# A change to a kernel

A Trainium2 kernel in raw Bass. Each change is traced through the code before it is run; then its result is given, and at the end why.

## The inputs

From the reference program:

~~~python
D_MODEL = 1024
BATCH = 1
SEQ = 256
DEPTH = 2
DEC_BATCH = 1
DEC_SEQ = 64
PAST_LEN = 512
CHUNK = 64
N_A_LAYERS = DEPTH // 2
N_B_LAYERS = DEPTH - N_A_LAYERS
N_DENSE = (DEPTH + 1) // 2
N_MOE = DEPTH // 2
GDN_HEADS = 8
GDN_DK = 128
GDN_DV = 128
GDN_QK_W = GDN_HEADS * GDN_DK
GDN_V_W = GDN_HEADS * GDN_DV
GDN_CONV_DIM = 2 * GDN_QK_W + GDN_V_W
GDN_IN_W = GDN_CONV_DIM + GDN_V_W + 2 * GDN_HEADS
CONV_W = 4
FOX_HEADS = 16
FOX_HEAD_DIM = D_MODEL // FOX_HEADS
FOX_W = FOX_HEADS * FOX_HEAD_DIM
KV_PROJ_W = 2 * FOX_W + FOX_HEADS
Q_BLOCK = 128
D_FF = 2816
N_EXPERTS = 8
TOP_K = 2
D_FF_EXPERT = 2816
NORM_EPS = 1e-6
kernel_name = "yoco_gdn_fox_stream_step"
~~~

The reference program's inputs, by name, type and shape:

~~~text
x_prompt: float32 [1, 256, 1024]
x_sample: float32 [1, 64, 1024]
c_prompt: float32 [1, 1024]
c_sample: float32 [1, 1024]
cache_k: float32 [1, 512, 16, 64]
cache_v: float32 [1, 512, 16, 64]
cache_logf: float32 [1, 512, 16]
state_delta: float32 [1, 1, 8, 128, 128]
state_conv: float32 [1, 1, 3, 3072]
ada_w: float32 [2, 1024, 6144]
ada_b: float32 [2, 6144]
pre_mix_g: float32 [2, 1024]
post_mix_g: float32 [2, 1024]
pre_ffn_g: float32 [2, 1024]
post_ffn_g: float32 [2, 1024]
gdn_w_in: float32 [1, 1024, 4112]
gdn_conv_w: float32 [1, 4, 3072]
gdn_a_log: float32 [1, 8]
gdn_dt_bias: float32 [1, 8]
gdn_o_gain: float32 [1, 128]
gdn_w_out: float32 [1, 1024, 1024]
kv_norm_g: float32 [1024]
kv_ada_w: float32 [1024, 2048]
kv_ada_b: float32 [2048]
kv_w: float32 [1024, 2064]
kv_b_f: float32 [16]
fox_w_q: float32 [1, 1024, 1024]
fox_w_o: float32 [1, 1024, 1024]
ffn_w_gate: float32 [1, 1024, 2816]
ffn_w_up: float32 [1, 1024, 2816]
ffn_w_down: float32 [1, 2816, 1024]
moe_router_w: float32 [1, 1024, 8]
moe_router_b: float32 [1, 8]
moe_w_gate: float32 [1, 8, 1024, 2816]
moe_w_up: float32 [1, 8, 1024, 2816]
moe_w_down: float32 [1, 8, 2816, 1024]
~~~

## The kernel

This version passes the check below. Parts that the changes do not touch are left out, as marked.

~~~python
import numpy as np
import concourse.bass as bass
import concourse.mybir as mybir
from concourse.alu_op_type import AluOpType as ALU
from contextlib import ExitStack
F32 = mybir.dt.float32
F32R = mybir.dt.float32r
I32 = mybir.dt.int32
U32 = mybir.dt.uint32
ACT = mybir.ActivationFunctionType
AX = mybir.AxisListType
P = 128
D = 1024
KT = D // P
TP, TS = 256, 64
T = TP + TS
# ... lines 17 to 19 left out
H, DK = 8, 128
# ... lines 21 to 31 left out
SPL = 3
# ... lines 33 to 35 left out
LOG_EXP = "natural_log_exp_and_others"
C_AT = 6
N_ADA = 6 * KT
ADA_GROUP = 8
# ... lines 40 to 44 left out
        self.sem, self.n = sem, 0
    def take(self, count):
        before = self.n
        self.n += count
        return before
class Serial:
    def __init__(self, sem):
        self.sem, self.n = sem, 0
# ... lines 53 to 86 left out
        _, name, k0, kts, c0, n = UP[j]
# ... lines 88 to 92 left out
    slabs, first = [], {}
    def cols(w, c0, n, kts=KT, k0=0):
# ... lines 95 to 126 left out
    before = {first["ffn_up"]: ADA_EARLY, first["kv_w"]: ADA_EARLY + 1}
# ... lines 128 to 140 left out
        self.slabs, self.first = slab_list(i)
# ... lines 142 to 153 left out
        self.eps = sb("eps", [P, 1])
        self.ones = sb("ones", [P, P])
# ... lines 156 to 165 left out
        self.ps = [ctx.enter_context(nc.psum_tensor(f"bank{b}", [P, 512], F32)) for b in range(8)]
# ... lines 167 to 176 left out
        self.sig = {n: Signal(self.sem(f"mix_{n}")) for n in ("scaled", "added", "squared", "summed", "part", "logs", "root", "coef",
                                                              "times", "by_act", "by_dve", "hi", "lo", "crossed", "grown", "old", "turned", "copied")}
# ... lines 179 to 209 left out
        kind, n = self.ring[p]
# ... lines 211 to 216 left out
        kind, n = self.ring[p]
# ... lines 218 to 239 left out
        words = self.used(n)
# ... lines 241 to 245 left out
        words = self.used(n)
# ... lines 247 to 258 left out
    def ada_load(self, sp, n):
        if n >= 2 * SPL:
            sp.wait_ge(self.ada_read, n - 2 * SPL + 1)
        sp.dma_start(self.ada_ring[n % (2 * SPL)], self.ada_src[n]).then_inc(self.ada_full[n % (2 * SPL)], 16)
# ... lines 263 to 279 left out
        for _ in range(min(count, self.ada_total - self.ada_done[eng])):
# ... lines 281 to 286 left out
    def ada_pe(self, pe, count=1):
        for g, j, n in self.ada_unit("pe", count):
            if j < ADA_GROUP:
                self.ada_arrived(pe, n)
                if j == 0 and g:
                    pe.wait_ge(self.ada_kept, g)
                block, half = divmod(j, 2)
                for q in range(KT // 2):
                    last = pe.matmul(self.ada_banks(g)[0][32 * q:32 * q + 32, :],
                                     self.c_pad[:, half * (KT // 2) + q, C_AT - 2 * block:C_AT - 2 * block + 32],
                                     self.ada_tile(n)[:, q, :], start=(j == 0), stop=(j == ADA_GROUP - 1))
                last.then_inc(self.ada_read, 1)
            else:
                pe.wait_ge(self.ada_copied, g + 1)
                for q in range(4):
                    last = pe.matmul(self.ada_banks(g)[1][:, 8 * q:8 * q + 8], self.ada_rows[:, q * P:(q + 1) * P], self.ada_sum[:],
                                     start=True, stop=True)
                last.then_inc(self.ada_turned, 1)
    def ada_act(self, act, count=1):
        for g, j, n in self.ada_unit("act", count):
            if j == ADA_GROUP:
                act.wait_ge(self.ada_read, n)
                act.activation(self.ada_rows[:], self.ada_banks(g)[0][:], ACT.Copy).then_inc(self.ada_copied, 1)
    def ada_dve(self, dve, count=1):
        for g, j, n in self.ada_unit("dve", count):
            if j == ADA_GROUP:
                dve.wait_ge(self.ada_turned, g + 1)
                tiles = slice(16 * ADA_ORDER[g], 16 * ADA_ORDER[g] + 16)
                mod = self.mod[:, tiles, :].rearrange("p (j q) s -> p q j s", q=4)
                bias = self.vec_a[:, tiles].rearrange("p (j q) -> p q j", q=4).unsqueeze(3).to_broadcast([P, 4, 4, 2])
                got = self.ada_banks(g)[1][:, 0:32].rearrange("p (q j s) -> p q j s", q=4, j=4)
                dve.tensor_tensor(mod, got, bias, ALU.add).then_inc(self.ada_kept, 1)
    def first_pe(self, pe, n):
        part, j = divmod(n, ADA_GROUP // 2)
        block, half = FIRST_BLOCKS[n // 2], n % 2
# ... lines 322 to 340 left out
        bias = self.vec_a[:, 0:16].rearrange("p (j q) -> p q j", q=4)[:, :, blocks].unsqueeze(3).to_broadcast([P, 4, 2, 2])
# ... lines 342 to 360 left out
def setup_phase(k):
    nc, i = k.nc, k.i
    x_tok = k.y_tok
    with nc.sbuf_tensor("row_squares", [P, D], F32) as row_squares, \
            nc.sbuf_tensor("rows_a", [112, P], F32) as rows_a, \
            nc.sbuf_tensor("rows_b", [89, P], F32) as rows_b, \
            nc.sbuf_tensor("conv_rows", [4 * QKV_T, 2, P], F32) as conv_rows, \
            nc.sbuf_tensor("block_masks", [P, 6, P], F32) as masks, \
            nc.sbuf_tensor("x_squares", [P, 3], F32) as ss, nc.sbuf_tensor("x_diag", [P, 3, P], F32) as diag, \
            nc.semaphore("rows_in") as rows_in, nc.semaphore("first_in") as first_in, nc.semaphore("x_root") as root, nc.semaphore("x_diag_ready") as diag_ready, \
            nc.semaphore("small_in") as small_in, nc.semaphore("const_ready") as const_ready, \
            nc.semaphore("turned") as turned, nc.semaphore("copied") as copied, \
            nc.semaphore("c_cleared") as cleared, nc.semaphore("c_ready") as cond_ready, nc.Block() as block:
        conds, first, loads, late = [], [], [], []
# ... lines 375 to 417 left out
        def _(sp):
            for n in range(ADA_GROUP // 2):
                k.ada_load(sp, n)
            k.load_through(sp, ADA_GROUP // 2)
# ... lines 422 to 533 left out
class Renewal:
    def __init__(self, k, gain, scale, shift, halves=True, residual=True, router=False):
        self.k, self.gain, self.scale, self.shift, self.hi, self.lo = k, gain, scale, shift, None, None
# ... lines 537 to 539 left out
        take = {n: s.take for n, s in k.sig.items()}
# ... lines 541 to 554 left out
        sig = self.k.sig
# ... lines 556 to 558 left out
            pe.wait_ge(sig["by_dve"].sem, self.by_dve0 + kt - self.n_act + 1)
    def timed(self, kt):
        return self.times0 + (kt + 1 if kt < 2 * self.one_by_one else kt // 2 + 1 + self.one_by_one)
    def scale_act(self, act, kt):
        k, sig = self.k, self.k.sig
        act.wait_ge(sig["times"].sem, self.timed(kt))
        for s, (c0, n) in enumerate(STREAMS):
            last = act.activation(k.yT[:, kt, c0:c0 + n], k.yT[:, kt, c0:c0 + n], ACT.Identity,
                                  scale=self.k_coef[:, kt, s:s + 1], bias=self.shift[:, kt, s:s + 1])
        last.then_inc(sig["by_act"].sem, 1)
    def scale_dve(self, dve, kt):
        k, sig = self.k, self.k.sig
# ... lines 571 to 574 left out
        last.then_inc(sig["by_dve"].sem, 1)
# ... lines 576 to 613 left out
        k, sig = self.k, self.k.sig
# ... lines 615 to 621 left out
                act.wait_ge(sig["by_dve"].sem, self.by_dve0 + kt - self.n_act + 1)
# ... lines 623 to 632 left out
        k, sig = self.k, self.k.sig
# ... lines 634 to 659 left out
def grown_by(k, eng, tiles):
    n = tiles.stop - tiles.start
    inv = k.squares[:, 2, :].unsqueeze(1).to_broadcast([P, n, T])
# ... lines 663 to 683 left out
def mixed_phase(k, n0, n_slabs, n_k, x_hi, x_lo, gate, gain, sums, renewal, row_out=None, modulation=False):
    nc, sig = k.nc, k.sig
# ... lines 686 to 688 left out
    take = {n: sig[n].take for n in sig}
    coef0, root0 = take["coef"](1), take["root"](2)
    squared0 = take["squared"](KT)
    summed0, crossed0, grown0, old0 = take["summed"](KT - 2), take["crossed"](KT + 1), take["grown"](KT - 1), take["old"](2 * KT - 1)
# ... lines 693 to 696 left out
    with nc.Block() as block:
        cross_sum, grown_sum, old_sum, cross = (sums[:, n, 0:T] for n in range(4))
        grown = (sums[:, 4, 0:T], sums[:, 5, 0:T])
        @block.sync
        def _(sp):
            if row_out is not None:
                sp.wait_ge(k.stores[0], k.n_store[0])
            last = k.at(n0 + n_slabs - 1)
            k.load_through(sp, last + (AHEAD + 2 if modulation else RAW))
            if row_out is not None:
                sp.wait_ge(sig["copied"].sem, copied0 + QKV_T // 4)
                for q in range(QKV_T // 4):
                    for s in range(2):
                        rows = slice(32 * (q % 4) + 3 * s, 32 * (q % 4) + 3 * s + 3)
                        k.store(sp, 0, k.o["conv"][s][0, 0][:, 512 * q:512 * q + 512], row_out[rows, q // 4, :])
            if modulation:
                k.load_through(sp, last + AHEAD + ADA_GROUP)
            if row_out is not None:
                sp.wait_ge(k.stores[0], k.n_store[0])
# ... lines 716 to 737 left out
            pe.wait_ge(sig["summed"].sem, summed0 + KT - 2)
            pe.matmul(sum_bank, k.ones[:], y_sum, start=True, stop=False)
            pe.wait_ge(sig["squared"].sem, squared0 + KT)
# ... lines 741 to 744 left out
            pe.wait_ge(sig["grown"].sem, grown0 + KT - 1)
# ... lines 746 to 756 left out
                    act.wait_ge(sig["summed"].sem, summed0 + t - 2)
                if t == 0:
                    act.wait_ge(sig["old"].sem, old0 + 2 * KT - 1)
                act.activation(y_sum if t == 0 else k.squares[:, t % 2, :], bank[:, 0:T], ACT.Square).then_inc(sig["squared"].sem, 1)
# ... lines 761 to 764 left out
                    act.wait_ge(sig["grown"].sem, grown0 + t - 2)
# ... lines 766 to 784 left out
            act.activation(r_y, r_y, ACT.Exp, scale=-0.5).then_inc(sig["root"].sem, 1)
            act.wait_ge(sig["crossed"].sem, crossed0 + KT + 1)
            run(act.activation(k.rstd, cross, ACT.Ln, scale=1.0 / D, bias=k.eps[:]))
            act.activation(k.rstd, k.rstd, ACT.Exp, scale=-0.5).then_inc(sig["root"].sem, 1)
# ... lines 789 to 793 left out
                    dve.wait_ge(sig["squared"].sem, squared0 + t + 1)
                    if t >= 2:
                        dve.wait_ge(sig["summed"].sem, summed0 + t - 1)
                    dve.tensor_tensor(y_sum, y_sum, k.squares[:, t % 2, :], ALU.add).then_inc(sig["summed"].sem, 1)
# ... lines 798 to 807 left out
                        dve.wait_ge(sig["grown"].sem, grown0 + t - 1)
                    dve.tensor_tensor(grown_sum, grown_sum, grown[t % 2], ALU.add).then_inc(sig["grown"].sem, 1)
# ... lines 810 to 827 left out
            dve.wait_ge(sig["root"].sem, root0 + 1)
# ... lines 829 to 861 left out
        for half, q in steps:
# ... lines 863 to 875 left out
def conv_phase(k, h32, h_hi, h_lo, qkv, z_silu, last_rows, lnb, g):
    nc, n0, n_slabs = k.nc, k.first["w_in"], 16
    scale, shift = k.mod_tiles(0, SC_M), k.mod_tiles(0, SH_M)
# ... lines 879 to 881 left out
    with nc.sbuf_tensor("xp", [P, 4, T + 6], F32) as xp, nc.sbuf_tensor("conv_acc", [P, 2, T + 3], F32) as acc, \
            nc.semaphore("z_ready") as z_ready, \
            nc.semaphore("xp_ready") as xp_ready, nc.semaphore("xp_ctx") as xp_ctx, nc.semaphore("conv_done") as conv_done, \
            nc.semaphore("conv_step") as conv_step, nc.semaphore("silu_done") as silu_done, \
            nc.semaphore("rows_kept") as rows_kept, nc.sbuf_tensor("gate_a", [P, 2, GC], F32) as ta, \
            nc.semaphore("ba_done") as ba_done, nc.semaphore("a_ready") as a_ready, nc.semaphore("exp_ready") as exp_ready, \
# ... lines 888 to 894 left out
        def _(sp):
            for n in range(n0 + 3, n0 + n_slabs):
                if n == n0 + RAW + 1:
                    for dst, src in k.late:
                        sp.dma_start(dst, src).then_inc(k.late_in, 16)
                k.load_through(sp, k.at(n))
# ... lines 901 to 941 left out
        def _(act):
# ... lines 943 to 966 left out
            for s in range(n_slabs):
# ... lines 968 to 977 left out
                if s == GATES_AT + 3:
# ... lines 979 to 984 left out
                    act.activation(ta[:].rearrange("p a j -> p (a j)"), ta[:].rearrange("p a j -> p (a j)"), ACT.Ln, bias=1.0).then_inc(exp_ready, 1)
# ... lines 986 to 1040 left out
        def _(pool):
            for t in range(QKV_T):
                if t >= 4:
                    pool.wait_ge(conv_done, t - 3)
                pool.memset(xp[:, t % 4, 0:3], 0.0)
                pool.tensor_copy(xp[:, t % 4, TP + 3:TP + 6], k.conv_cols[:, t, 4:7]).then_inc(xp_ctx, 1)
# ... lines 1047 to 1096 stand in the diff
    HALF = P // 2
    scratch = k.raw[:].rearrange("p a n -> p (a n)")
    def words(a, n):
        a = (a + SLAB * (k.slot(k.first["w_out"]) - k.first["w_out"])) % (RAW * SLAB)
        return scratch[:, a:a + n]
    with ExitStack() as mem:
        def sb(name, shape):
            return mem.enter_context(nc.sbuf_tensor(name, shape, F32))
# ... lines 1105 to 1113 left out
        inv = [words(6144 + 1024 * c, 1024).rearrange("p (h n) -> p h n", n=P) for c in range(2)]
# ... lines 1115 to 1118 left out
        gc_sum, nb_ready, gcol_exp, ug_ready, rows_done = (sem(n) for n in (
            "gc_sum", "nb_ready", "gcol_exp", "ug_ready", "rows_done"))
        et_exp, et_ready, eg_ready, tail_sum, tail_ready, gram_done = (sem(n) for n in (
            "et_exp", "et_ready", "eg_ready", "tail_sum", "tail_ready", "gram_done"))
        lt_done, diag_ready, at_done, y0_ready = (sem(n) for n in ("lt_done", "diag_ready", "at_done", "y0_ready"))
        v_turned, v_ready, k_turned, k_ready, x0_turned, x0_ready = (sem(n) for n in (
            "v_turned", "v_ready", "k_turned", "k_ready", "x0_turned", "x0_ready"))
        p_done, w_ready, xy_done, xy_ready = (sem(n) for n in ("p_done", "w_ready", "xy_done", "xy_ready"))
        join_done, join_ready = sem("join_done"), sem("join_ready")
        ks_done, r_ready, u_done, u_ready, s_done, s_ready, o_done = (sem(n) for n in (
# ... lines 1129 to 1134 stand in the diff
        logs, logs0 = sig["logs"].sem, sig["logs"].take(5)
        root, root0 = sig["root"].sem, sig["root"].take(5)
# ... lines 1137 to 1140 left out
        block = mem.enter_context(nc.Block())
        b = k.ps
        U = (0, 1, 2)
        S = 2
# ... lines 1145 to 1147 left out
        sq = (y_end, halves_of[0], halves_of[1], y_end, halves_of[0])
# ... lines 1149 to 1158 left out
        cols = (slice(0, P), slice(P, TP), slice(TP, T))
        lower, upper = slice(0, HALF), slice(HALF, P)
        both = (lower, upper)
        steps = [(n, u) for n in range(1, LEVELS + 1) for u in U]
        def q_of(u):
            return qkv[:, 0:H, cols[u]]
        def k_of(u):
            return qkv[:, H:2 * H, cols[u]]
        def v_of(u):
# ... lines 1168 to 1173 stand in the diff
            return bank[:].rearrange("p (h n) -> p h n", n=P)
        def eg_of(u):
# ... lines 1176 to 1183 left out
            return b[1 + j % 2]
        def xy_banks(j):
# ... lines 1186 to 1191 stand in the diff
            sp.wait_ge(join_done, 2)
            k.load_through(sp, k.at(n_out + 2))
            sp.wait_ge(join_done, 4)
            sp.wait_ge(xy_ready, len(steps))
            k.load_through(sp, k.at(n_out + 3))
            sp.wait_ge(s_ready, 2)
            k.store(sp, 0, o["delta"][1][0, 0].rearrange("h a e -> a h e"), last_state[1])
            sp.wait_ge(s_ready, 3)
            k.store(sp, 0, o["delta"][0][0, 0].rearrange("h a e -> a h e"), last_state[0])
        @block.tensor
        def _(pe):
            def rows(u):
# ... lines 1204 to 1206 left out
                if u < S:
                    for half in range(2):
                        last = pe.matmul(b[1 + half][:], k.ones[:], ug[:, 512 * half:512 * half + 512], start=True, stop=True)
                else:
                    for part, rs in enumerate(both):
                        pe.matmul(b[2][rs, 0:256], k.ones[rs, 0:HALF], ug[rs, 256 * part:256 * part + 256], start=True, stop=False)
# ... lines 1213 to 1220 stand in the diff
                if u < S:
                    for h in range(H):
                        for rs in both:
                            pe.matmul(by64(b[3])[rs, h, :], key[:, h, rs], key[:, h, rs], start=True, stop=True)
                    for h in range(H):
                        pe.matmul(by64(b[4])[lower, h, :], key[:, h, lower], key[:, h, upper], start=True, stop=True)
# ... lines 1227 to 1250 left out
            def turn_x(u):
                pe.wait_ge(y0_ready, u + 1)
# ... lines 1253 to 1259 stand in the diff
                last.then_inc(x0_turned, 1)
            def product(j):
# ... lines 1262 to 1296 left out
            def join(c):
# ... lines 1298 to 1300 left out
                for h in range(H):
                    last = pe.matmul(bank[lower, h, :], w[c][upper, h, :], inv[c][upper, h, HALF:P], start=True, stop=True)
# ... lines 1303 to 1305 left out
                    last = pe.matmul(by128(banks[h // 4])[:, h % 4, :], lhs[:, h, :], rhs[:, h, :], start=True, stop=True)
                return last
# ... lines 1308 to 1330 stand in the diff
            pe.wait_ge(x0_ready, 3)
            for h in range(H):
                rs, j = part_of(h)
                last = pe.matmul(by128(b[7])[rs, j, :], k_of(S)[:, h, :], state[1][:, h, :], start=True, stop=True)
# ... lines 1335 to 1337 left out
            for j in range(len(steps)):
                update(j)
                k.ada_pe(pe, 1)
# ... lines 1341 to 1356 left out
            pe.wait_ge(cleared, 2)
            pe.wait_ge(join_ready, 3)
            per_head((b[3], b[4]), inv[0], v_tok[0]).then_inc(u_done, 1)
# ... lines 1360 to 1378 left out
            per_head((b[1], b[7]), inv[1], v_tok[1]).then_inc(u_done, 1)
            def norm_sum(n):
                pe.wait_ge(squared, squared0 + n + 1)
                pe.wait_ge(gated, gated0 + min(n, 2) + 1)
                if n >= 3:
                    pe.wait_ge(logs, logs0 + n - 1)
                pe.matmul(sum_bank[n][:], k.ones[:], sq[n], start=True, stop=True).then_inc(summed, 1)
# ... lines 1386 to 1406 left out
        def _(dve):
# ... lines 1408 to 1441 left out
            def decayed(u):
                dve.wait_ge(gram_done, u + 1)
                dve.wait_ge((et_ready, et_exp)[u == S], u + 1)
                e = et_of(u)
                if u < S:
                    for rs in both:
                        dve.scalar_tensor_tensor(lt[u][rs, :, :], by64(b[3])[rs, :, :], -1.0, e[rs, :, rs], ALU.mult, ALU.mult)
                    dve.scalar_tensor_tensor(l_off[u], by64(b[4])[lower, :, :], -1.0, e[lower, :, upper], ALU.mult, ALU.mult).then_inc(lt_done, 1)
# ... lines 1450 to 1460 left out
            def first(u):
                dve.wait_ge(diag_ready, u + 1)
                nh = heads_of[u]
                dve.tensor_tensor(y[u], lt[u], k.masks[:, 0, :].unsqueeze(1).to_broadcast([P, nh, HALF]), ALU.mult).then_inc(y0_ready, 1)
            def keys(u):
# ... lines 1466 to 1472 left out
                else:
                    last = dve.tensor_tensor(k_tail[u][:], by128(b[3]), tail[:, u, 0:4].unsqueeze(2).to_broadcast([P, 4, DK]), ALU.mult)
# ... lines 1475 to 1480 left out
            def add_state(s, u, old, new):
                for h in range(H):
# ... lines 1483 to 1501 stand in the diff
            run(dve.tensor_scalar(gcol[:], gcol[:], -1.0, None, ALU.mult))
            k.ada_dve(dve, 8)
            for j, (n, u) in enumerate(steps):
# ... lines 1505 to 1508 left out
                dve.tensor_tensor(w[u], by64(p_bank(j), nh), k.masks[:, n, :].unsqueeze(1).to_broadcast([P, nh, HALF]), ALU.mult).then_inc(w_ready, 1)
# ... lines 1510 to 1523 left out
            def gate(n):
                dve.wait_ge(squared, squared0 + n + 1)
                dve.scalar_tensor_tensor(piece(oT, n), shaped(from_bank[n][:], n), k.vec_b[:, 72:73], piece(z_silu, n), ALU.mult,
                                         ALU.mult).then_inc(gated, 1)
            def normed(n):
                dve.wait_ge(root, root0 + n + 1)
# ... lines 1530 to 1552 left out
            normed(3)
            normed(4)
            low(3)
# ... lines 1556 to 1564 stand in the diff
                if u < S:
                    pool.wait_ge(et_exp, u + 1)
                    pool.affine_select(out=et_of(u), in_=et_of(u), compare_op=ALU.is_ge, fill=0.0, base=0, pattern=[[0, H], [1, P]],
                                       channel_multiplier=-1).then_inc(et_ready, 1)
                pool.wait_ge(et_ready, min(u + 1, 2))
                pool.wait_ge(lt_done, u + 1)
                for n, rs in enumerate(both):
                    last = pool.affine_select(out=lt[u], in_=lt[u], compare_op=ALU.not_equal, fill=1.0, base=-HALF * n,
                                              pattern=[[0, heads_of[u]], [-1, HALF]], channel_multiplier=1)
# ... lines 1574 to 1579 stand in the diff
                act.wait_ge(rows_done, u + 1)
                act.wait_ge(nb_ready, 1)
                if u:
                    act.wait_ge(at_done, u)
                e, banks = et_of(u), (b[1], b[2])
                if u < S:
                    act.wait_ge(diff_done, u + 1)
                    last = act.activation(e, e, ACT.Exp)
# ... lines 1588 to 1598 left out
                act.activation(tail[:, u, 0:heads_of[u]], tail[:, u, 0:heads_of[u]], ACT.Exp).then_inc(tail_ready, 1)
# ... lines 1600 to 1605 left out
                act.wait_ge(x0_turned, u + 1)
                act.activation(x[u], by64(b[7], heads_of[u]), ACT.Copy).then_inc(x0_ready, 1)
            def rows_out(u, banks):
# ... lines 1609 to 1622 stand in the diff
            values(2)
            first(2)
            k.ada_act(act, 8)
            for j, (n, u) in enumerate(steps):
                k.ada_act(act, 1)
# ... lines 1628 to 1637 left out
                if j == len(steps) - 1:
                    for c in range(2):
                        act.wait_ge(join_done, c + 1)
                        act.activation(w[c][upper, :, :], by64((b[7], b[2])[c])[upper, :, :], ACT.Copy).then_inc(join_ready, 1)
                    k.ada_act(act, 1)
                    k.ada_act(act, 5)
                    for c in range(2):
                        act.wait_ge(join_done, c + 3)
                        act.activation(inv[c][lower, :, HALF:P], by64((b[1], b[7])[c])[lower, :, :], ACT.Copy).then_inc(join_ready, 1)
# ... lines 1647 to 1651 left out
            def square(n):
                act.wait_ge(o_done, (1, 2, 2, 3, 4)[n])
                act.activation(sq[n], from_bank[n][:], ACT.Square).then_inc(squared, 1)
            def invert(n):
                act.wait_ge(summed, summed0 + n + 1)
                act.activation(inverse[n], sum_bank[n][:], ACT.Ln, scale=1.0 / DK, bias=k.eps[:]).then_inc(logs, 1)
                act.wait_ge(logs, logs0 + n + 1)
                act.activation(inverse[n], inverse[n], ACT.Exp, scale=-0.5).then_inc(root, 1)
# ... lines 1660 to 1662 left out
            act.wait_ge(k.ada_read, ADA_EARLY * ADA_GROUP)
# ... lines 1664 to 1682 left out
def copy_phase(k, n0, n_slabs, n_k, x_hi, x_lo, dst, scale=1.0, renewal=None, rows=None, caches=None, modulation=False):
# ... lines 1684 to 1689 left out
        def _(sp):
            if caches is not None:
                caches.sp(sp)
            if rows is not None:
                rows.far_bias.load(sp, 0, 2, rows.far_bias.first)
            k.load_through(sp, k.at(n0 + n_slabs - 1) + RAW)
            if rows is not None:
                rows.sp(sp)
        @block.tensor
        def _(pe):
            def bank_free(tile):
                if tile >= 6:
                    pe.wait_ge(emptied, emptied0 + tile - 5)
                if rows is not None:
                    rows.values.bank_free(pe, tile)
            if modulation:
                k.ada_pe(pe, 1)
            dense_tiles(k, pe, n0, n_slabs, n_k, x_hi, x_lo, k.ps[0:6], bank_free,
                        None if renewal is None else (lambda kt: renewal.high_ready(pe, kt), lambda kt: renewal.ready(pe, kt)),
                        aside=modulated(k, pe) if modulation else rows.turns(pe) if rows is not None else None)
        @block.scalar
        def _(act):
            def finish(group):
                act.wait_ge(k.split_read, n0 + (group + 1) * len(n_k))
                for t in (2 * group, 2 * group + 1):
                    act.activation(dst[:, t, :], k.ps[t % 6][:, 0:T], ACT.Copy, scale=scale).then_inc(emptied, 1)
            if renewal is not None:
                renewal.act(act)
            k.ahead_hi(act, n0 + AHEAD - 1)
            if rows is not None:
                rows.values.keep(act, KT - 2)
                rows.values.keep(act, KT - 1)
            for s in range(n_slabs):
                if s >= 1 and s % len(n_k) == 0:
                    finish(s // len(n_k) - 1)
                k.ahead_hi(act, n0 + s + AHEAD)
                if s == 0 and modulation:
                    k.ada_act(act, ADA_GROUP + 1)
            finish(groups - 1)
        @block.gpsimd
        def _(pool):
            if caches is not None:
                renewal.ready(pool, KT - 1)
                caches.pool(pool)
        @block.vector
        def _(dve):
            if renewal is not None:
                renewal.dve(dve)
            for s in range(n_slabs):
                if rows is not None and s == 1:
                    rows.dve(dve, 2)
                    rows.dve(dve, 3)
                k.ahead_lo(dve, n0 + s + AHEAD)
                if s == 2 and modulation:
                    k.ada_dve(dve, ADA_GROUP + 1)
                if rows is not None and s < 2:
                    rows.dve(dve, 4 * s)
                    rows.dve(dve, 4 * s + 1)
def ffn_up_phase(k, h_hi, h_lo, a_hi, a_lo, renewal):
    nc, n0, n_slabs = k.nc, k.first["ffn_up"], FT
    with nc.sbuf_tensor("gate_silu", [P, 2, T], F32) as gs, \
            nc.semaphore("gate_ready") as gate_ready, nc.semaphore("a_ready") as a_ready, \
            nc.semaphore("a_hi_ready") as hi_ready, nc.semaphore("a_lo_ready") as lo_ready, nc.Block() as block:
        a32 = (k.rstd, k.y_flat[:, KT * T:KT * T + T])
        @block.sync
        def _(sp):
            k.load_through(sp, k.at(n0 + n_slabs - 1) + RAW)
        @block.tensor
        def _(pe):
            def bank_free(tile):
                if tile >= 6:
                    pe.wait_ge(a_ready, (tile - 6) // 2 + 1)
            k.ada_pe(pe, 1)
            dense_tiles(k, pe, n0, n_slabs, [KT], h_hi, h_lo, k.ps[0:6], bank_free,
                        (lambda kt: renewal.high_ready(pe, kt), lambda kt: renewal.ready(pe, kt)), aside=modulated(k, pe))
        @block.scalar
        def _(act):
            def silu(f):
                act.wait_ge(k.split_read, n0 + f + 1)
                if f >= 2:
                    act.wait_ge(a_ready, f - 1)
                act.activation(gs[:, f % 2, :], k.ps[2 * f % 6][:, 0:T], ACT.Silu).then_inc(gate_ready, 1)
            def high(f):
                act.wait_ge(a_ready, f + 1)
                act.activation(a_hi[:, f, :], a32[f % 2], ACT.Copy).then_inc(hi_ready, 1)
            renewal.act(act)
            k.ahead_hi(act, n0 + AHEAD - 1)
            for s in range(n_slabs):
                if s >= 1:
                    silu(s - 1)
                k.ahead_hi(act, n0 + s + AHEAD)
                if s == 0:
                    k.ada_act(act, ADA_GROUP + 1)
                if s >= 1:
                    high(s - 1)
            silu(n_slabs - 1)
            high(n_slabs - 1)
        @block.vector
        def _(dve):
            def product(f):
                dve.wait_ge(gate_ready, f + 1)
                if f >= 2:
                    dve.wait_ge(lo_ready, f - 1)
                dve.tensor_tensor(a32[f % 2], k.ps[(2 * f + 1) % 6][:, 0:T], gs[:, f % 2, :],
                                  ALU.mult).then_inc(a_ready, 1)
            def low(f):
                dve.wait_ge(hi_ready, f + 1)
                dve.tensor_tensor(a_lo[:, f, :], a32[f % 2], a_hi[:, f, :], ALU.subtract).then_inc(lo_ready, 1)
            renewal.dve(dve)
            k.ahead_lo(dve, n0 + AHEAD - 1)
            for s in range(n_slabs):
                if s >= 1:
                    product(s - 1)
                k.ahead_lo(dve, n0 + s + AHEAD)
                if s == 2:
                    k.ada_dve(dve, ADA_GROUP + 1)
                if s >= 1:
                    low(s - 1)
            product(n_slabs - 1)
            low(n_slabs - 1)
def value_phase(k, h_hi, h_lo, h32, v_new, logf, past_logf, neg_rows, neg_far, past_k, k_past_t, caches_in, query, turns):
    nc, n0, n_slabs = k.nc, k.first["kv_w2"], 4
    with nc.sbuf_tensor("lf_t", [P, 3, FH], F32) as lt, \
            nc.semaphore("lf_done") as lf_done, nc.semaphore("lf_pre") as pre, nc.semaphore("lf_ln") as ln_ready, \
            nc.semaphore("lf_ready") as ready, nc.semaphore("sums_done") as sums_done, nc.semaphore("sums_kept") as sums_kept, \
# ... lines 1815 to 1817 left out
        rows_done, rows_done0, rows_kept, rows_kept0 = k.sig["grown"].sem, k.sig["grown"].take(1), k.sig["old"].sem, k.sig["old"].take(1)
# ... lines 1819 to 1828 left out
        def _(sp):
            k.load_through(sp, k.at(n0 + n_slabs - 1) + RAW)
            sp.wait_ge(ready, 1)
            k.store(sp, 0, k.o["logf"][0][0].rearrange("(t p) h -> p t h", p=P), logf[:, 0:2, :])
            k.store(sp, 0, k.o["logf"][1][0], logf[0:TS, 2, :])
            sp.wait_ge(sums_kept, 1)
            sp.dma_start(neg_far, neg_rows[0:FH, TP:TP + PAST]).then_inc(caches_in, 16)
# ... lines 1836 to 1924 left out
        def _(pool):
            pool.wait_ge(turns.turned, turns.turned0 + 2 * n_slabs - 2)
            pool.memset(v_new[TS:P, 2, 3 * 256:D], 0.0)
# ... lines 1928 to 1967 left out
        self.first, self.rest = first, rest
# ... lines 1969 to 1986 left out
            *((k.sig[name].sem, k.sig[name].take(KT)) for name in ("squared", "summed", "crossed")))
# ... lines 1988 to 1992 left out
    def take(self, act, j, bank):
        prompt, sample = self.by_column[j]
        if 2 <= j < KT - 2:
            act.wait_ge(self.turned, self.turned0 + j - 1)
        act.activation(prompt, bank[:, 0:TP], ACT.Copy)
        act.activation(sample, bank[:, TP:T], ACT.Copy).then_inc(self.taken, 1)
# ... lines 1999 to 2019 left out
        t, half = divmod(n, 2)
# ... lines 2021 to 2027 left out
        t, half = divmod(n, 2)
# ... lines 2029 to 2032 left out
        at = {(0, 2 * KT - 1): (0, 1), (1, 3): (2,), (1, 6): (3,), (1, 12): (4,), (1, 2 * KT - 1): (5,)}
# ... lines 2034 to 2052 left out
C_NEW = 6 * P
C_PAST = C_NEW + TS
SCORES = C_PAST + PAST
T_PAST, T_NEW = 6 * P, 6 * P + PAST
def attention_phase(k, qT, k_new, k_past, v_new, v_past, caches_in, neg_rows, far_bias, mask, o_hi, o_lo, slots, cleared_in, n_next):
    nc = k.nc
    with ExitStack() as mem:
# ... lines 2060 to 2068 left out
        high_copied, out_copied, cleared, early_high = sem("out_hi"), sem("out_copied"), sem("cleared"), sem("early_high")
        far_scored, far_freed = k.sig["scaled"].sem, k.sig["added"].sem
        far_scored0, far_freed0 = k.sig["scaled"].take(FPAIRS), k.sig["added"].take(FPAIRS)
        block = mem.enter_context(nc.Block())
# ... lines 2073 to 2075 left out
        pieces = ((0, P), (3 * P, 4 * P), (P, 3 * P), (4 * P, 6 * P), (C_NEW, SCORES))
# ... lines 2077 to 2079 left out
        def _(sp):
            sp.wait_ge(caches_in, 80)
            sp.dma_start(v_past[:], k.i["cache_v"][0].rearrange("(t p) h d -> p t (h d)", p=P)).then_inc(caches_in, 16)
            sp.wait_ge(far_bias.rest, 32)
            sp.wait_ge(zeroed, 1)
            sp.dma_start(slots.rearrange("(n p) d -> p n d", p=P),
                         zero[:].unsqueeze(1).to_broadcast([P, NE * SLOTS // P, D])).then_inc(cleared_in, 16)
            sp.wait_ge(cleared_in, 48)
        @block.gpsimd
        def _(pool):
            pool.memset(zero[:], 0.0).then_inc(zeroed, 1)
# ... lines 2091 to 2167 left out
                def take(out, scores, bias, so_far, lowest):
                    return dve.tensor_tensor_reduce(out, scores, bias, -1.0, so_far, ALU.add, ALU.min, lowest)
# ... lines 2170 to 2266 left out
def moe_phase(k, mem, renewal, h32, h_tok, row, w, idx_f, idx, rounds, slots, scattered_in, y_in, final, gates_ready):
# ... lines 2268 to 2280 left out
    with ExitStack() as sems:
# ... lines 2282 to 2290 left out
        picked, one, two, place = (sb(n, [P, 3, NE]) for n in ("picked", "one", "two", "place"))
# ... lines 2292 to 2296 left out
        last_ready, last_ready0 = k.sig["grown"].sem, k.sig["grown"].take(1)
# ... lines 2298 to 2303 left out
        block = sems.enter_context(nc.Block())
# ... lines 2305 to 2310 left out
        both = ((slice(0, 2), P), (slice(2, 3), TS))
# ... lines 2312 to 2417 left out
        def _(pe):
# ... lines 2419 to 2502 left out
            def run_round(r):
                def slab(e, j):
                    m = n0 + e * EXPERT_SLABS + j
                    pe.wait_ge(k.raw_split, r * ROUND_SLABS + (m + 1))
                    cols, kts = (UP[j][5], UP[j][3]) if j < UP_SLABS else (D, 2)
# ... lines 2508 to 2561 left out
        def _(act):
# ... lines 2563 to 2613 left out
            def scale(r, t, by):
# ... lines 2615 to 2798 left out
class Final:
# ... lines 2800 to 2802 left out
        self.scaled0, self.whole0, self.root0 = (k.sig[n].take(c) for n, c in (("scaled", 3), ("added", 3), ("root", 3)))
        self.told, self.told0 = k.sig["squared"].sem, k.sig["squared"].take(6)
        self.summed, self.summed0 = k.sig["summed"].sem, k.sig["summed"].take(2)
        self.squared, self.squared0 = k.sig["logs"].sem, k.sig["logs"].take(1)
# ... lines 2807 to 2809 left out
    def act(self, act):
        k, sums, root = self.k, self.sums, self.k.sig["root"].sem
# ... lines 2812 to 2816 left out
        for t in range(2):
            act.wait_ge(self.summed, self.summed0 + t + 1)
# ... lines 2819 to 2824 left out
        last.then_inc(self.squared, 1)
        act.wait_ge(self.squared, self.squared0 + 1)
        run(act.activation(sums[0:nt, 2:3], sums[0:nt, 3:4], ACT.Identity, bias=sums[0:nt, 2:3]))
        inverse(2)
    def dve(self, dve, gate, banks):
        k, sums, rows = self.k, self.sums, self.rows
        def whole(t):
# ... lines 2832 to 2835 left out
            last.then_inc(self.summed, 1)
        def gated(t):
            dve.wait_ge(self.summed, self.summed0 + t + 1)
            dve.tensor_tensor(rows[:, t, :], k.y_tok[:, t, :], gate[:, 0, :], ALU.mult).then_inc(self.gated, 1)
        def row(t):
            nt = TOKEN_TILES[t][1]
            dve.wait_ge(k.sig["root"].sem, self.root0 + t + 1)
# ... lines 2843 to 2852 left out
        dve.wait_ge(self.squared, self.squared0 + 1)
# ... lines 2854 to 2864 left out
def build(nc, i, o):
    ctx = ExitStack()
    with ctx:
        k = Kernel(nc, ctx, i, o)
        squares = ctx.enter_context(ExitStack())
        k.squares = squares.enter_context(nc.sbuf_tensor("squares", [P, 3, T], F32))
# ... lines 2871 to 2877 left out
        k.masks = early.enter_context(nc.sbuf_tensor("masks", [P, 6, TS], F32))
# ... lines 2879 to 2889 left out
        with ExitStack() as gdn:
            def sb(name, shape, dt=F32):
                return gdn.enter_context(nc.sbuf_tensor(name, shape, dt))
            with nc.sbuf_tensor("z_silu", [P, H, T], F32) as z_silu:
# ... lines 2894 to 2896 left out
            with nc.sbuf_tensor("qkv", [P, QKV_T, T], F32) as qkv:
# ... lines 2898 to 2901 left out
            with nc.sbuf_tensor("lnb", [P, GC], F32) as lnb, nc.sbuf_tensor("g", [P, GC], F32) as g:
                with ExitStack() as s:
                    h32 = k.yT
                    h_hi, h_lo = parts(s, "h_mix0")
                    conv_phase(k, h32, h_hi, h_lo, qkv, z_silu, last_rows, lnb, g)
                split.close()
# ... lines 2908 to 2914 stand in the diff
                k.split_limit = k.first["w_o"]
                delta_phase(k, qkv, lnb, g, k.yT, z_silu, o_hi, o_lo, last_rows)
# ... lines 2917 to 2986 left out
~~~

## The check

Each version is built for the chip and then run in the instruction-level simulator with its race detector on. The run must end, and the outputs must be finite and agree with the reference within bounds. A version can fail by a data race, a semaphore race, a deadlock, NaN or inf, wrong values, a read of memory that it has not written, or a refusal by the build. The simulator fills memory that was never written with NaN and refuses most reads of bytes that still belong to an earlier tile. The race detector takes semaphore waits and drains, with what follows from them, as order. Queue order serves between TensorE's matmuls and transposes, except in the row-tile case below; on another engine it does not order a compute instruction's write after an earlier compute instruction's read, whatever the distance. It also counts as data races, when nothing orders them, two engines on one PSUM bank and 32-partition quadrant, reads included; two matmuls from different row tiles of one tiling mode into one bank and quadrant; and two Pool instructions in which different Q7 cores both read or both write the same 16 partitions, the cores being counted from each operand's start partition. A wait on an engine's compute instruction covers its earlier compute instructions. Most reads of SBUF or PSUM bytes last written under another tensor's name are refused, padding included.

## Change 1, to the kernel above

~~~diff
--- before.py
+++ after.py
@@ -1047,50 +1047,6 @@
                 pool.wait_ge(xp_ready, t + 1)
                 pool.tensor_copy(last_rows[:, t, 0:3], xp[:, t % 4, TP:TP + 3])
                 pool.tensor_copy(last_rows[:, t, 3:6], xp[:, t % 4, T + 3:T + 6]).then_inc(rows_kept, 1)
-def unit_phase(k, qkv):
-    nc, pieces = k.nc, 2 * H * T // 512
-    flat = qkv[:, 0:2 * H, :].rearrange("p t n -> p (t n)")
-    sig = k.sig
-    squared, squared0 = sig["squared"].sem, sig["squared"].take(pieces)
-    summed, summed0 = sig["summed"].sem, sig["summed"].take(pieces)
-    logs, logs0 = sig["logs"].sem, sig["logs"].take(pieces)
-    root, root0 = sig["root"].sem, sig["root"].take(pieces)
-    with nc.sbuf_tensor("unit_sq", [P, 4, 512], F32) as sq, nc.sbuf_tensor("unit_inv", [P, pieces, 512], F32) as inv, \
-            nc.Block() as block:
-        @block.sync
-        def _(sp):
-            for n in range(ADA_GROUP, ADA_GROUP + 2 * SPL):
-                k.ada_load(sp, n)
-        @block.scalar
-        def _(act):
-            act.preload_act_table_set(LOG_EXP)
-            for j in range(pieces):
-                act.wait_ge(summed, summed0 + j + 1)
-                act.activation(inv[:, j, :], k.ps[1 + j % 4][:], ACT.Ln, bias=k.eps[:]).then_inc(logs, 1)
-            for j in range(pieces):
-                act.wait_ge(logs, logs0 + j + 1)
-                act.activation(inv[:, j, :], inv[:, j, :], ACT.Exp, scale=-0.5).then_inc(root, 1)
-            k.ada_act(act, 5)
-        @block.tensor
-        def _(pe):
-            for j in range(pieces):
-                pe.wait_ge(squared, squared0 + j + 1)
-                if j >= 4:
-                    pe.wait_ge(logs, logs0 + j - 3)
-                pe.matmul(k.ps[1 + j % 4][:], k.ones[:], sq[:, j % 4, :], start=True, stop=True).then_inc(summed, 1)
-            k.ada_pe(pe, 5)
-        @block.vector
-        def _(dve):
-            for j in range(pieces):
-                if j >= 4:
-                    dve.wait_ge(summed, summed0 + j - 3)
-                x = flat[:, j * 512:(j + 1) * 512]
-                dve.tensor_tensor(sq[:, j % 4, :], x, x, ALU.mult).then_inc(squared, 1)
-            for j in range(pieces):
-                dve.wait_ge(root, root0 + j + 1)
-                x = flat[:, j * 512:(j + 1) * 512]
-                dve.scalar_tensor_tensor(x, x, DK ** -0.5 if j < pieces // 2 else 1.0, inv[:, j, :], ALU.mult, ALU.mult)
-            k.ada_dve(dve, 5)
 LEVELS = 5
 def delta_phase(k, qkv, lnb, g, oT, z_silu, hi, lo, last_rows):
     nc, i, o = k.nc, k.i, k.o
@@ -1129,6 +1085,13 @@
             "ks_done", "r_ready", "u_done", "u_ready", "s_done", "s_ready", "o_done"))
         state_in, cleared = sem("state_in"), sem("inv_cleared")
         sig = k.sig
+        UNITS = 10
+        unit_squared, unit_squared0 = sig["squared"].sem, sig["squared"].take(4)
+        pool_squared, pool_squared0 = sig["grown"].sem, sig["grown"].take(UNITS - 4)
+        unit_summed, unit_summed0 = sig["summed"].sem, sig["summed"].take(UNITS)
+        unit_logs, unit_logs0 = sig["logs"].sem, sig["logs"].take(UNITS)
+        unit_root, unit_root0 = sig["root"].sem, sig["root"].take(UNITS)
+        unit_ready, unit_ready0 = sig["by_dve"].sem, sig["by_dve"].take(UNITS)
         squared, squared0 = sig["squared"].sem, sig["squared"].take(5)
         gated, gated0 = sig["added"].sem, sig["added"].take(5)
         summed, summed0 = sig["summed"].sem, sig["summed"].take(5)
@@ -1168,6 +1131,16 @@
             return qkv[:, 2 * H:3 * H, cols[u]]
         def at_of(u):
             return qkv[:, 2 * H:3 * H, cols[u]]
+        unit_sq = [words(6144 + 512 * j, 512) for j in range(4)]
+        unit_inv = [words(a, 512) for a in (1536, 4608, 2048, 5120, 3072, 3584, 4096, 2560, 5632, 8704)]
+        def unit_piece(j):
+            u, kind, half = (j // 4, j // 2 % 2, j % 2) if j < 8 else (S, j % 2, 0)
+            first = (1 - kind) * H + 4 * half
+            return qkv[:, first:first + (4 if u < S else H), cols[u]]
+        def unit_shaped(a, j):
+            return a.rearrange("p (h n) -> p h n", n=P if j < 8 else TS)
+        def unit_bank(j):
+            return b[3 + j % 4] if j < 8 else b[7]
         def by64(bank, nh=H):
             return bank[:, 0:nh * HALF].rearrange("p (h n) -> p h n", n=HALF)
         def by128(bank):
@@ -1186,6 +1159,8 @@
             return (b[3], b[4]) if j % 2 == 0 else (b[5], b[6])
         @block.sync
         def _(sp):
+            for n in range(ADA_GROUP, ADA_GROUP + 2 * SPL):
+                k.ada_load(sp, n)
             sp.dma_start(state[1][:], i["state_delta"][0, 0].rearrange("h a e -> a h e")).then_inc(state_in, 16)
             for n in range(ADA_GROUP + 2 * SPL, ADA_EARLY * ADA_GROUP):
                 k.ada_load(sp, n)
@@ -1213,8 +1188,25 @@
                     pe.matmul(b[2][:, 0:256], k.ident[:], k.neg_mask[:].unsqueeze(1).to_broadcast([P, 4, HALF]), start=False, stop=True)
                     last = pe.matmul(b[1][:], k.ones[:], ug[:, 0:512], start=True, stop=True)
                 last.then_inc(rows_done, 1)
+            def unit_sums(first, last):
+                for j in range(first, last):
+                    if j < 4:
+                        pe.wait_ge(unit_squared, unit_squared0 + j + 1)
+                    else:
+                        pe.wait_ge(pool_squared, pool_squared0 + j - 3)
+                    if 4 <= j < 8:
+                        pe.wait_ge(unit_logs, unit_logs0 + j - 3)
+                    elif j == 8:
+                        pe.wait_ge(nb_ready, 1)
+                        pe.wait_ge(gcol_exp, 1)
+                    elif j == 9:
+                        pe.wait_ge(unit_logs, unit_logs0 + 9)
+                    pe.matmul(unit_bank(j)[:], k.ones[:], unit_sq[j % 4], start=True, stop=True).then_inc(unit_summed, 1)
             def gram(u):
                 q, key = q_of(u), k_of(u)
+                pe.wait_ge(unit_ready, unit_ready0 + (4, 8, 10)[u])
+                if u == 0:
+                    pe.wait_ge(unit_logs, unit_logs0 + 8)
                 if u:
                     pe.wait_ge(k_ready, u)
                     pe.wait_ge(at_done, u)
@@ -1253,7 +1245,7 @@
                 if u:
                     pe.wait_ge(x0_ready, u)
                 else:
-                    pe.wait_ge(gcol_exp, 1)
+                    pe.wait_ge(unit_logs, unit_logs0 + UNITS)
                 for h in range(heads_of[u]):
                     for rs in both:
                         last = pe.matmul(by64(b[7])[rs, h, :], y[u][rs, h, :], k.ident[rs, rs], start=True, stop=True)
@@ -1308,23 +1300,33 @@
             for part, rs in enumerate(both):
                 pe.matmul(b[7][rs, 2 * H:GC], k.tri_incl[rs, rs], g[rs, 2 * H:GC], start=True, stop=True)
             pe.matmul(b[7][:, 0:2 * H], k.tri_incl[:], g[:, 0:2 * H], start=True, stop=True).then_inc(gc_sum, 1)
+            unit_sums(0, 2)
             rows(0)
+            unit_sums(2, 4)
+            k.ada_pe(pe, 1)
+            unit_sums(4, 8)
+            k.ada_pe(pe, 1)
             gram(0)
-            k.ada_pe(pe, 3)
+            unit_sums(8, 10)
+            k.ada_pe(pe, 1)
             turn_v(0)
             k.ada_pe(pe, 1)
             rows(1)
             turn_k(0)
+            k.ada_pe(pe, 1)
             turn_x(0)
             gram(1)
-            k.ada_pe(pe, 4)
+            k.ada_pe(pe, 3)
             turn_v(1)
+            k.ada_pe(pe, 1)
             rows(2)
             turn_k(1)
             turn_x(1)
+            k.ada_pe(pe, 2)
             gram(2)
             turn_v(2)
             turn_k(2)
+            k.ada_pe(pe, 2)
             turn_x(2)
             k.ada_pe(pe, 4)
             pe.wait_ge(state_in, 16)
@@ -1483,19 +1485,39 @@
                     last = dve.scalar_tensor_tensor(new[:, h, :], old[:, h, :], g_last[:, u, h:h + 1], by128(b[5 + h // 4])[:, h % 4, :],
                                                     ALU.mult, ALU.add)
                 last.then_inc(s_ready, 1)
+            def unit_square(j):
+                x = unit_piece(j)
+                dve.tensor_tensor(unit_shaped(unit_sq[j], j), x, x, ALU.mult).then_inc(unit_squared, 1)
+            def unit_scale(first, last):
+                for j in range(first, last):
+                    dve.wait_ge(unit_root, unit_root0 + j + 1)
+                    x = unit_piece(j)
+                    dve.scalar_tensor_tensor(x, x, DK ** -0.5 if j in (2, 3, 6, 7, 9) else 1.0, unit_shaped(unit_inv[j], j), ALU.mult,
+                                             ALU.mult).then_inc(unit_ready, 1)
+            unit_square(0)
+            unit_square(1)
             decays(0)
+            unit_square(2)
+            unit_square(3)
             dve.wait_ge(gc_sum, 1)
             dve.tensor_tensor(nb[:], lnb[:], b[7][:, 0:GC], ALU.subtract).then_inc(nb_ready, 1)
             dve.wait_ge(nb_ready, 1)
             for u in U:
                 if u < S:
                     diffs(u)
+                if u == 0:
+                    unit_scale(0, 4)
                 tails(u)
                 if u < S:
                     decays(u + 1)
+                if u == 0:
+                    unit_scale(4, 8)
+                elif u == 1:
+                    unit_scale(8, UNITS)
+                dve.wait_ge(unit_ready, unit_ready0 + (8 if u == 0 else UNITS))
                 decayed(u)
-                if u == 0:
-                    k.ada_dve(dve, 4)
+                if u == 1:
+                    k.ada_dve(dve, ADA_GROUP + 1)
                 first(u)
                 keys(u)
             dve.wait_ge(gcol_exp, 1)
@@ -1556,9 +1578,10 @@
             low(4)
         @block.gpsimd
         def _(pool):
-            for c in range(2):
-                pool.memset(inv[c][upper, :, 0:HALF], 0.0).then_inc(cleared, 1)
-            pool.wait_ge(cleared, 2)
+            for j in range(4, UNITS):
+                pool.wait_ge(unit_summed, unit_summed0 + j - 3)
+                x = unit_piece(j)
+                pool.tensor_tensor(unit_shaped(unit_sq[j % 4], j), x, x, ALU.mult).then_inc(pool_squared, 1)
             for u in U:
                 if u:
                     pool.wait_ge(diag_ready, u)
@@ -1574,6 +1597,10 @@
                     if n == 0:
                         k.pool_chain.on(pool)(last)
                 last.then_inc(diag_ready, 1)
+            pool.wait_ge(unit_summed, unit_summed0 + UNITS)
+            pool.wait_ge(diag_ready, 3)
+            for c in range(2):
+                pool.memset(inv[c][upper, :, 0:HALF], 0.0).then_inc(cleared, 1)
         @block.scalar
         def _(act):
             def exps(u):
@@ -1609,14 +1636,31 @@
                 for half in range(heads_of[u] // 4):
                     last = act.activation(v_tok[u][:, 4 * half:4 * half + 4, :], by128(banks[half]), ACT.Copy)
                 last.then_inc(u_ready, 1)
+            def unit_log(first, last):
+                for j in range(first, last):
+                    act.wait_ge(unit_summed, unit_summed0 + j + 1)
+                    act.activation(unit_inv[j], unit_bank(j)[:], ACT.Ln, bias=k.eps[:]).then_inc(unit_logs, 1)
+            def unit_exp(first, last):
+                for j in range(first, last):
+                    act.wait_ge(unit_logs, unit_logs0 + j + 1)
+                    act.activation(unit_inv[j], unit_inv[j], ACT.Exp, scale=-0.5).then_inc(unit_root, 1)
+            act.preload_act_table_set(LOG_EXP)
+            unit_log(0, 2)
+            unit_exp(0, 2)
+            unit_log(2, 4)
             act.wait_ge(gc_sum, 1)
             act.wait_ge(nb_ready, 1)
             act.activation(gcol[:], b[7][:, 0:GC], ACT.Exp).then_inc(gcol_exp, 1)
+            unit_exp(2, 4)
+            unit_log(4, 8)
             exps(0)
-            k.ada_act(act, 4)
+            unit_exp(4, 8)
+            unit_log(8, 10)
+            unit_exp(8, 10)
             values(0)
             exps(1)
             first(0)
+            k.ada_act(act, ADA_GROUP + 1)
             values(1)
             exps(2)
             first(1)
@@ -2908,7 +2952,6 @@
                 ring = gdn.enter_context(ExitStack())
                 k.ada_buffers(ring, "delta")
                 k.ada_units(range(1, ADA_EARLY))
-                unit_phase(k, qkv)
                 ring.close()
                 split = ctx.enter_context(ExitStack())
                 k.split_buffers(split, "main")
~~~

### Trace

1. The diff, hunk by hunk.
 - `unit_phase` is deleted: its block, its `unit_sq` and `unit_inv` tensors, banks 1 to 4, 5 ada units per engine, and 6 ada loads.
 - New takes: `squared` 4, `grown` 6, `summed`, `logs`, `root` and `by_dve` 10 each.
 - `unit_sq` sits at scratch words 6144 to 8192. `unit_inv` has ten 512-word pieces of scratch. `unit_bank` is b3 to b6, then b7.
 - SP: ada loads 8 to 13 move to the front of the delta block.
 - PE: `unit_sums` is added, `gram` gets new waits, `turn_x(0)` waits on logs, and the ada units are respread.
 - DVE: `unit_square` and `unit_scale` are added, and ada becomes 9 units at u == 1.
 - Pool: six squarings come first, and the two `inv` memsets move to the end.
 - ACT: preload, `unit_log`, `unit_exp`, and ada of 9 after `first(0)`.
 - The call of `unit_phase` goes.

2. Shapes. For j = 0, u = 0, kind 0, first = 8: keys 8 to 11, 128 columns, 512 words. For j = 3, kind 1, half 1: queries 4 to 7. For j = 7, u = 1, queries 4 to 7. For j = 8, keys 8 to 15 by 64 columns, again 512 words; j = 9 is queries 0 to 7. The scale `DK ** -0.5` falls on 2, 3, 6, 7, 9, exactly the queries. `gram` waits for 4, 8, 10 finished pieces, which are u = 0, 1 and S complete. Values are unchanged.

3. Semaphore takes. Increments per step: DVE 4 on `squared`, Pool 6 on `grown` (j = 4 to 9), PE 10 on `summed`, ACT 10 each on `logs` and `root`, DVE 10 on `by_dve`. Each equals its take. The norm stage takes afterwards from the same semaphores, `squared` then being raised by ACT instead of DVE. Can ACT raise it early? `square(n)` waits for `o_done`, which PE raises long after its own unit waits. No mixed count arises.

4. Ring of `unit_sq`. Pool's j = 4 waits `unit_summed0 + 1`, so piece 0 has been read; j = 8 waits 5, so piece 4 in the same slot has been read; j = 9 waits 6. PE j = 4 waits `pool_squared0 + 1`, and j = 9 waits 6. Closed both ways.

5. Banks of the sums. Pieces 0 to 3 fill b3 to b6. Piece 4 waits `unit_logs0 + 1`, so ACT has read b3; piece 7 waits 4. `gram(0)` writes b3 to b6, and its wait `unit_logs0 + 8` covers all four banks. Piece 8 goes to b7, where `gc_sum` landed: DVE reads it for `nb`, ACT for `gcol`, and the waits `nb_ready` 1 and `gcol_exp` 1 cover both. Piece 9 waits for log 8. `turn_x(0)` now waits for log 10, which also follows `gcol_exp` on ACT. No two engines meet on a bank here. The Trainium skill's page "PSUM — Partial Sum Buffer" asks for guarding by bank and quadrant; these are whole-bank guards.

6. Read-write hazards on `qkv`. `unit_scale(j)` overwrites x in place, after a square that read x. It waits `unit_root0 + j + 1`; that exp follows log j, which follows sum j, which waited for square j on DVE or Pool. So the earlier read is ordered even on DVE itself. ACT's exp rereads its own Ln result after `unit_logs0 + j + 1`. Both close on semaphores.

7. Pool cores. A memset starting at partition 64 gives partitions 64 to 79 to core 0, whereas full-height instructions give them to core 4. The old code separated them with `pool.wait_ge(cleared, 2)`, which is removed. Are the moved memsets separated? They follow `pool.wait_ge(diag_ready, 3)`, raised by the last `affine_select` of u = 2, and that covers the earlier selects and squarings. The two memsets start at the same partition, so the same cores write. Pool has no instruction after them in the block. Closed.

8. The memsets overwrite `unit_sq` bytes (6144 to 8192). `unit_summed0 + UNITS` says all reads are done, and squares were written before the sums. PE waits `cleared` 2 before `per_head(..., inv[0], ...)`. The join reads only columns `HALF:P`, which the memset does not write. Closed.

9. Deadlock, first half. DVE squares 0 and 1, runs `decays(0)`, and squares 2 and 3. PE sums 0 and 1, does `rows(0)`, then sums 2 and 3. ACT logs and exps 0 and 1, then logs 2 and 3. Sums 4 to 7 need Pool squares after sums 0 to 3 and logs 1 to 4: available. ACT reaches `gcol` after `nb_ready`, which DVE raises after `gc_sum`. Then `unit_exp(2, 4)` frees `unit_scale(0, 4)`, which frees `gram(0)`; ACT's `unit_log(4, 8)` comes before `exps(0)`, so log 8 does not wait on it. `exps(0)` needs `diff_done` and the tail sums; DVE runs `diffs(0)`, the four scales, then `tails(0)`, and neither `diffs(0)` nor the four scales needs `exps(0)`. Sum 9 needs log 9 pieces, after `exps(0)`. `unit_scale(4, 8)` needs root 8, issued after `exps(0)` and before sum 8 is needed. No cycle.

10. Ada counts. PE before: 5 + 3 + 1 + 4 + 4 = 17. After: 1 + 1 + 1 + 1 + 1 + 3 + 1 + 2 + 2 + 4 = 17. ACT 5 + 4 = 9 and DVE 5 + 4 = 9, now `ADA_GROUP + 1` each. PE's eighth unit comes after `gram(1)` and the ninth after `turn_v(1)`. The ninth waits for ACT's copy, which sits after `first(0)` and needs `turn_x(0)`, already issued, and the eight reads. DVE's 9 units stand after `decayed(1)`, which needs `gram(1)`; PE's ninth precedes `turn_x(1)`, which needs `first(1)`. The tenth PE unit waits for `ada_kept`, and comes after `turn_x(1)`. No cycle. Waits inside the left-out middles of `turn_v` and `turn_k` are not visible, but their relative order is unaltered.

11. Loads. n = 8 waits `ada_read` 3 and n = 13 waits 8, counts the first group has reached. They use `ada_ring` after `ring.close()`, as loads from 14 on do; the split buffers over those bytes are guarded by ACT's `act.wait_ge(k.ada_read, ADA_EARLY * ADA_GROUP)`.

12. `unit_inv` against the scratch's other tenants, whose layout is left out. Every piece is a slice of `k.raw`, so the name is the same, and each is written by Ln before being read. DVE waits for `unit_ready` 8 before `decayed(0)` and 10 before `decayed(1)`, so writers of `lt`, `y`, `w` and `x` follow. `exps(1)` waits `at_done` 1 and `exps(2)` waits 2. The writes that precede those waits are `diffs(0)`, `decays(0)`, `decays(1)`, `exps(0)` and `values(0)`, and the first 1536 words are left unused by the pieces. Where `et`, `ug` and `v_tok` lie is not printed; no overlap can be shown. Slab loads start only after `join_done` 2 in this block.

13. Operands: Pool's `tensor_tensor` touches SBUF only, ACT reads PSUM and writes fp32 SBUF, and DVE's operands start at partition 0. Removed tensors only free space. Preloading `LOG_EXP` covers Ln and Exp.

14. No fault follows from the printed lines. The riskiest new access is the late memset over the `unit_sq` bytes with shifted Pool cores; it closes on `pool.wait_ge(diag_ready, 3)` and `unit_summed0 + UNITS`. The remaining doubt is an unordered overlap in the unprinted scratch map, which would be a data race. A pass is forecast.

Verdict before the run: it passes the check (chance of passing: 75 in 100).

### Result

The version passed the check. It also gave the right result on a Trainium2 chip.

## Why change 1 passed

A near version failed with a data race:

~~~text
RaceCondition: Serialization hazard (Pool instruction with Q7 core 4 writing SBUF partitions 64-79 then Pool instruction with Q7 core 0 writing SBUF partitions 64-79): the earlier instruction is Pool instruction #148 and engine Pool is only synchronized with Pool instructions through #147 when the current instruction issues; two Q7 cores both reading, or both writing, the same 16 SBUF partitions at the same time can corrupt data and hang the Pool engine (seen on trn2 hardware). Make the Pool engine wait for the earlier instruction's completion before it issues the current one.
Earlier instruction:
[cut]
~~~

From that version to this one:

~~~diff
--- before.py
+++ after.py
@@ -1599,4 +1599,5 @@
                 last.then_inc(diag_ready, 1)
             pool.wait_ge(unit_summed, unit_summed0 + UNITS)
+            pool.wait_ge(diag_ready, 3)
             for c in range(2):
                 pool.memset(inv[c][upper, :, 0:HALF], 0.0).then_inc(cleared, 1)
~~~

The easiest place to break is the move of the two `inv` memsets from the start of the Pool queue to its end. Each starts at partition 64 (`upper`), so core 0 writes partitions 64-79. The `affine_select` calls on `lt[u]` span all 128 partitions, so there core 4 writes 64-79.

The message states the deciding rule: two Q7 cores writing the same 16 partitions need a wait on the earlier instruction. The GPSIMD page agrees that consecutive Pool instructions are no barrier between cores.

The near version had only `pool.wait_ge(unit_summed, unit_summed0 + UNITS)`, which covers the squarings through PE. The loop's own waits, `pool.wait_ge(diag_ready, u)`, reach 2 at most, and `k.pool_chain.on(pool)(last)` is attached to the first of the two selects. The final select for u = 2 was therefore uncovered. The message fits: Pool was synchronized through #147, and #148 is likely that select.

`pool.wait_ge(diag_ready, 3)` waits for its completion, and a wait on an engine's compute instruction covers its earlier compute instructions. In the kernel before the change the memsets came first, and `pool.wait_ge(cleared, 2)` stood between them and the full-height work.

The bytes are safe too: all ten sums have read `unit_sq` by then, and PE waits for `cleared` 2 before the `per_head` that reads `inv[0]`; `join` reads only the columns `HALF:P`, which the memsets do not write.

The trace in hindsight. The forecast was right. Step 7 decided it: it counts the cores from start 64 against start 0 and closes on `diag_ready` 3, the line that the near version lacks.

Step 12 is false in "The writes that precede those waits are `diffs(0)`, `decays(0)`, `decays(1)`, `exps(0)` and `values(0)`". Before the wait for 10, DVE also runs `tails(0)`, `decayed(0)`, `first(0)`, `keys(0)`, `diffs(1)`, `tails(1)` and `decays(2)`.

The recounts hold: 17 PE units, 9 on ACT and DVE, and `ada_read` 3 to 8.

Step 12 rested on the left-out scratch layout and step 11 partly on left-out buffers. The simulator pass settles both doubts for the check.

To carry over. When Pool instructions that start at another partition are moved behind full-height ones, recount the Q7 cores from each start and check that a wait covers the very last earlier Pool instruction, since a wait on another engine's count may cover only the earlier ones.
